# A change to a kernel

A Trainium2 kernel in Tile. Each change is traced through the code before it is run; then its result is given, and at the end why.

## The inputs

From the reference program:

~~~python
D_MODEL = 1024
BATCH = 1
SEQ = 2048
DEPTH = 1
CHUNK = 64
A_HEADS = 4
A_HEAD_DIM = 64
A_WIDTH = A_HEADS * A_HEAD_DIM
SGU_BLOCK = 128
B_WIDTH = 256
CONV_WIDTH = 31
C_HEADS = 8
C_HEAD_DIM = 64
C_WIDTH = C_HEADS * C_HEAD_DIM
DECAY_LORA = 64
ICLR_LORA = 64
MIX_WIDTH = A_WIDTH + B_WIDTH + C_WIDTH
PLE_DIM = 256
C_SHIFT_COLS = 3 * C_WIDTH + DECAY_LORA + ICLR_LORA
IN_COLS = 3 * A_WIDTH + 3 * B_WIDTH + C_SHIFT_COLS + C_WIDTH
RMS_EPS = 1e-6
LN_EPS = 1e-5
GN_EPS = 64e-5
DECAY_SCALE = math.exp(-0.5)
kernel_name = "hybrid_sgu_conformer_rwkv7_stream"
_drawn_inputs = setup_inputs
def setup_inputs(seed: int = 0) -> dict:
    key = jax.random.key(seed)
    ks = jax.random.split(key, 40)
    f32 = jnp.float32
    def nrm(k, shape, scale):
        return jax.random.normal(k, shape, f32) * scale
    def gain(k, shape):
        return 1.0 + 0.05 * jax.random.normal(k, shape, f32)
    L = DEPTH
    return {
        'x': nrm(ks[0], (BATCH, SEQ, D_MODEL), 1.0),
        'p': nrm(ks[1], (DEPTH, BATCH, SEQ, PLE_DIM), 1.0),
        'pre_norm_g': gain(ks[2], (L, D_MODEL)),
        'w_in': nrm(ks[3], (L, D_MODEL, IN_COLS), D_MODEL ** -0.5),
        'sgu_ln_g': gain(ks[4], (L, A_WIDTH)),
        'sgu_ln_b': nrm(ks[5], (L, A_WIDTH), 0.01),
        'sgu_w': nrm(ks[6], (L, A_HEADS, SGU_BLOCK, SGU_BLOCK), SGU_BLOCK ** -0.5),
        'sgu_b': 1.0 + nrm(ks[7], (L, A_HEADS, SGU_BLOCK), 0.1),
        'conv_w': nrm(ks[8], (L, CONV_WIDTH, B_WIDTH), CONV_WIDTH ** -0.5),
        'conv_b': nrm(ks[9], (L, B_WIDTH), 0.01),
        'conv_ln_g': gain(ks[10], (L, B_WIDTH)),
        'conv_ln_b': nrm(ks[11], (L, B_WIDTH), 0.01),
        'pw_w': nrm(ks[12], (L, B_WIDTH, B_WIDTH), B_WIDTH ** -0.5),
        'pw_b': nrm(ks[13], (L, B_WIDTH), 0.01),
        'shift_mu': jax.random.uniform(ks[14], (L, C_SHIFT_COLS), f32),
        'w0': nrm(ks[15], (L, C_WIDTH), 0.5),
        'w_up': nrm(ks[16], (L, DECAY_LORA, C_WIDTH), 0.5 * DECAY_LORA ** -0.5),
        'a0': nrm(ks[17], (L, C_WIDTH), 0.5),
        'a_up': nrm(ks[18], (L, ICLR_LORA, C_WIDTH), 0.5 * ICLR_LORA ** -0.5),
        'k_k': 0.85 + nrm(ks[19], (L, C_WIDTH), 0.05),
        'k_a': gain(ks[20], (L, C_WIDTH)),
        'r_k': nrm(ks[21], (L, C_HEADS, C_HEAD_DIM), 0.1),
        'lnx_g': gain(ks[22], (L, C_WIDTH)),
        'lnx_b': nrm(ks[23], (L, C_WIDTH), 0.01),
        'w_out': nrm(ks[24], (L, MIX_WIDTH, D_MODEL), MIX_WIDTH ** -0.5),
        'post_norm_g': gain(ks[25], (L, D_MODEL)),
        'ple_w': nrm(ks[26], (L, PLE_DIM, D_MODEL), PLE_DIM ** -0.5),
        'ple_gate_w': nrm(ks[27], (L, D_MODEL, D_MODEL), D_MODEL ** -0.5),
        'ple_gate_b': nrm(ks[28], (L, D_MODEL), 0.01),
    }
def setup_inputs(seed=0):
    import zlib
    import numpy as np
    out = dict(_drawn_inputs(seed))
    spreads = {}
    factors = {'sgu_ln_g': 4.287,
     'sgu_ln_b': 46.773,
     'conv_b': 8.0,
     'conv_ln_g': 4.609,
     'conv_ln_b': 59.558,
     'pw_b': 40.9,
     'k_k': 64.0,
     'lnx_b': 30.131,
     'ple_gate_b': 43.271,
     'sgu_b': 4.385,
     'w_up': 4.712,
     'k_a': 5.031,
     'lnx_g': 6.005}
    for name, (base, spread) in spreads.items():
        noise = np.random.default_rng([zlib.crc32(name.encode()), seed]).standard_normal(out[name].shape)
        drawn = base * np.exp(spread * noise) if base else spread * noise
        out[name] = __import__('jax').numpy.asarray(drawn.astype(out[name].dtype))
    for name, factor in factors.items():
        out[name] = (out[name] * factor).astype(out[name].dtype)
    return out
~~~

## The kernel

This version passes the check below. Parts that the changes do not touch are left out, as marked.

~~~python
import heapq
import math
from collections import defaultdict, deque
from contextlib import ExitStack
import concourse.bass as bass
import concourse.tile as tile
from concourse import mybir
from concourse.masks import make_identity
from concourse._compat import with_exitstack
F32 = mybir.dt.float32
F32R = mybir.dt.float32r
AF = mybir.ActivationFunctionType
ALU = mybir.AluOpType
AX = mybir.AxisListType
T = 2048
D = 1024
HT = 1024
DECAY = math.exp(-0.5)
RMS_EPS = 1e-6
LN_EPS = 1e-5
GN_EPS = 64e-5
V_PRE, V_MU, V_W0, V_A0, V_KK, V_KA, V_RK, V_LG, V_LB = 0, 8, 21, 25, 29, 33, 37, 41, 45
V_CB, V_CG, V_CBB, V_PB, V_SG, V_CW = 49, 51, 53, 55, 57, 59
V_N = 59 + 62
BUFS = {"L": 12, "mk": 8, "inv": 6, "w": 6, "jk": 1, "pg": 1, "ri": 1, "yc": 2, "yn": 1, "h": 2}
@with_exitstack
def hybrid_kernel(ctx, tc, x, x_t, w_in, vecs, wup, pw_w, sgu_wt, sgu_lnb, sgu_b,
                  w_out, post_g, p_t, ple_w, gate_w, gate_b, out):
    nc = tc.nc
    sb = ctx.enter_context(tc.tile_pool(name="sb", bufs=1))
    psp = ctx.enter_context(tc.tile_pool(name="ps", bufs=1, space=bass.MemoryType.PSUM))
    dr = ctx.enter_context(tc.tile_pool(name="dr", bufs=1, space=bass.MemoryType.DRAM))
    ab_s = dr.tile([4, 128, T], F32, name="ab_s")
    ar_s = dr.tile([32, 128, 4, 128], F32, name="ar_s")
    bk_s = dr.tile([32, 128, 4, 2, 64], F32, name="bk_s")
    v_s = dr.tile([T, 2, 4, 64], F32, name="v_s")
    bo_s = dr.tile([4, 128, T], F32, name="bo_s")
    sg_s = dr.tile([4, 128, T], F32, name="sg_s")
    mx_s = dr.tile([T, D], F32, name="mx_s")
    wo_s = dr.tile([8, 128, 2, 1024], F32, name="wo_s")
    w_s = dr.tile([29, 128, 2, 1024], F32, name="w_s")
    uid = [0]
    def nm(s):
        uid[0] += 1
        return f"{s}{uid[0]}"
    def new(tag, shape=(128, 1024), dt=F32):
        return sb.tile(list(shape), dt, tag=tag, bufs=BUFS[tag], name=nm(tag))
    def at(v):
        tc.cur_priority = int(v * 1000)
    def run(streams):
        heap = []
        for i, g in enumerate(streams):
            heapq.heappush(heap, (next(g), i, g))
        while heap:
            t, i, g = heapq.heappop(heap)
            at(t)
            try:
                heapq.heappush(heap, (next(g), i, g))
            except StopIteration:
                pass
    def zps():
        return psp.tile([128, 1024], F32, tag="z", bufs=2, name=nm("z"))
    def mps(shape=(128, 512), tag="m"):
        return psp.tile(list(shape), F32, tag=tag, bufs=2, name=nm(tag))
    epsr = sb.tile([128, 3], F32, name="epsr")
# ... lines 66 to 68 left out
    warm = sb.tile([128, 1], F32, name="warm")
    nc.scalar.activation(warm, epsr[:, 0:1], AF.Sqrt)
    ident = sb.tile([128, 128], F32, name="ident")
    make_identity(nc, ident)
    ones64 = sb.tile([128, 128], F32R, name="ones64")
    onesm = sb.tile([128, 128], F32R, name="onesm")
    mask = sb.tile([128, 128], F32, name="mask")
# ... lines 76 to 79 left out
    cen = sb.tile([128, 128], F32, name="cen")
# ... lines 81 to 93 left out
    unit = sb.tile([128, 62], F32, name="unit")
# ... lines 95 to 107 left out
    vc = sb.tile([128, V_N], F32, name="vc")
    nc.scalar.copy(vc, vps)
    om = sb.tile([128, 17], F32, name="om")
# ... lines 111 to 114 left out
    def col(i):
        return vc[:, i:i + 1]
# ... lines 117 to 121 left out
    def s_const():
# ... lines 123 to 131 left out
        for j in range(2):
            hi = slice(64 * j, 64 * j + 64)
            for lo in (0, 64):
                nc.scalar.copy(wup_h[lo:lo + 64, j], wup_t[hi])
            nc.gpsimd.tensor_tensor(out=wup_l[hi], in0=wup_t[hi], in1=wup_h[hi, j], op=ALU.subtract)
        nc.sync.dma_start(out=pw_t, in_=pw_w.rearrange("(k p) n -> p k n", p=128))
        yield 1.5
# ... lines 139 to 146 left out
    zl = sb.tile([128, 13], F32, name="zl")
    halo = sb.tile([128, 2, 30], F32, name="halo")
    nc.gpsimd.memset(halo, 0.0)
    pc = sb.tile([128, 32, 4], F32, name="pc")
    def rstd(dst, src, scale, eps_col, n):
        nc.scalar.activation(dst, src, AF.Sqrt, scale=scale, bias=epsr[:, eps_col:eps_col + 1])
        nc.vector.reciprocal(dst, dst)
    def norm_h(g):
        xt = []
        if g == 0:
            for i in range(4):
# ... lines 158 to 162 left out
                rs = sb.tile([128, 2], F32, tag="rs1", bufs=2, name=nm("rs"))
# ... lines 164 to 169 left out
        ssq = sb.tile([128, 4], F32, tag="ssq", bufs=2, name=nm("ssq"))
# ... lines 171 to 174 left out
        rs = sb.tile([128, 4], F32, tag="rs", bufs=2, name=nm("rs"))
# ... lines 176 to 183 left out
        for k2 in range(4):
# ... lines 185 to 188 left out
            xt += [xk[:, 0], xk[:, 1]]
        X[g] = (xt, rb[:, 1], nc.vector if g % 2 == 0 else nc.gpsimd)
    def parts(src, eng):
        hl = [new("mk", dt=F32R) for _ in range(2)]
        nc.scalar.copy(hl[0], src)
        eng.tensor_tensor(out=hl[1], in0=src, in1=hl[0], op=ALU.subtract)
        return hl
    def sums(ps, ones, hls, sl):
        n = 0
        for hl in hls:
            for t in hl:
                nc.tensor.matmul(ps, lhsT=ones, rhs=t[:, sl], start=(n == 0), stop=(n == 2 * len(hls) - 1))
                n += 1
    def recip(t):
        for g in range(4):
            nc.vector.reciprocal(t[:, g * 256:(g + 1) * 256], t[:, g * 256:(g + 1) * 256])
    def build_h(xr, t):
        h = new("h", (128, 2, 8, 512), F32R)
        if len(xr) == 4:
            for i, xi in enumerate(xr):
                sl = slice(i * 128, (i + 1) * 128)
                for b in range(2):
# ... lines 211 to 218 left out
                    nc.scalar.copy(h[:, 0, k4, sl], xb)
                    nc.vector.tensor_tensor(out=h[:, 1, k4, sl], in0=xb, in1=h[:, 0, k4, sl], op=ALU.subtract)
            return h
        xt, rb, eng = xr
        for k in range(8):
# ... lines 224 to 226 left out
            nc.vector.scalar_tensor_tensor(out=h[:, 1, k, :], in0=xt[k], scalar=col(V_PRE + k),
                                           in1=h[:, 0, k, :], op0=ALU.mult, op1=ALU.subtract)
        return h
    def load_w(*cts, tag="w"):
# ... lines 231 to 234 left out
        for wr, ct in zip(wrs, cts):
            ws = [new("w", dt=F32R) for _ in range(2)]
            nc.scalar.copy(ws[0], wr)
            nc.gpsimd.tensor_tensor(out=ws[1], in0=wr, in1=ws[0], op=ALU.subtract)
            for j in range(2):
                nc.sync.dma_start(out=w_s[ct, :, j], in_=ws[j].bitcast(F32))
            r.append(ws)
        return r if len(cts) > 1 else r[0]
    def again(ct):
        ws = [new("w", dt=F32R) for _ in range(2)]
        for j in range(2):
            nc.sync.dma_start(out=ws[j].bitcast(F32), in_=w_s[ct, :, j])
        return ws
    def gemm1(z, ws, h, g):
        n = 0
        for k in range(8):
            for a, b in ((0, 0), (0, 1), (1, 0)):
                nc.tensor.matmul(z[:, g * 512:(g + 1) * 512], lhsT=ws[a][:, k * 128:(k + 1) * 128],
                                 rhs=h[:, b, k, :], start=(n == 0), stop=(n == 23))
                n += 1
                yield 0.216
    def gemm(z, ws, h, g):
        for _ in gemm1(z, ws, h, g):
            pass
    def gemm_t(z, ws, h, first):
        def product(i, a, b, k, start, stop):
            nc.tensor.matmul(z[:, i * 256:(i + 1) * 256], lhsT=h[:, b, k, i * 128:(i + 1) * 128],
                             rhs=ws[k // 4][a][:, (k % 4) * 256:(k % 4 + 1) * 256], start=start, stop=stop)
        if first:
            for i in range(4):
                for n, (a, b) in enumerate(((0, 0), (0, 1), (1, 0))):
                    for k in range(8):
                        product(i, a, b, k, n == 0 and k == 0, n == 2 and k == 7)
            return
        for j in range(2):
            for k in range(8):
                for n, (i, a, b) in enumerate((i, a, b) for a, b in ((0, 0), (0, 1), (1, 0)) for i in (j, j + 2)):
                    product(i, a, b, k, k == 0 and n < 2, k == 7 and n > 3)
    def shift(j, half, z, tag="L"):
        o = new(tag)
        nc.scalar.activation(o, z, AF.Identity, scale=om[:, j:j + 1])
        nc.vector.scalar_tensor_tensor(out=o[:, 1:], in0=z[:, :HT - 1], scalar=col(V_MU + j), in1=o[:, 1:],
                                       op0=ALU.mult, op1=ALU.add)
        if half == 1:
            nc.vector.scalar_tensor_tensor(out=o[:, 0:1], in0=zl[:, j:j + 1], scalar=col(V_MU + j),
                                           in1=o[:, 0:1], op0=ALU.mult, op1=ALU.add)
        else:
            nc.scalar.copy(zl[:, j:j + 1], z[:, HT - 1:HT])
        return o
    def ch(t):
        return t.rearrange("p (c s) -> p c s", s=64)
    def split(dst_hi, dst_lo, src):
        nc.scalar.copy(dst_hi, src)
        nc.vector.tensor_tensor(out=dst_lo, in0=src, in1=dst_hi, op=ALU.subtract)
    ORDER = [2, 8, 3, 6, 24, 9, 7, 12, 16, 13, 20, 17, 21, 4, 14, 0, 18, 22, 15, 19, 5, 23, 1, 10, 11, 25, 26, 27, 28]
    NG = len(ORDER)
    NT = 6
    LORD = [2, 3] + [ct for ct in ORDER if ct not in (2, 3)]
    TG = {ct: i for i, ct in enumerate(ORDER)}
    W, Z, H, X = {}, {}, {}, {}
    XO = ((-1, -0.94, -0.92, -0.88, -0.86), (-0.84, -0.83, -0.82, -0.81, -0.8))
    def s_weights():
        for half in range(2):
            for n, ct in enumerate(LORD):
                if half == 0 and n < 3:
                    yield -0.95
                    if n == 0:
                        W[0, 2], W[0, 3] = load_w(2, 3, tag="inv")
                    elif n == 2:
                        yield -0.93
                        W[0, ct] = load_w(ct, tag="inv")
                elif half == 0:
                    yield n - 2.5
                    W[0, ct] = load_w(ct, tag="inv" if n == 2 else "w")
                elif n < NG - NT + 2:
                    yield NG + n - 2.5
                    W[1, ct] = again(ct)
    def s_wout():
        for k in range(8):
            yield NG + 14.3 + k
            wr = new("w")
            nc.sync.dma_start(out=wr, in_=w_out[k * 128:(k + 1) * 128, :])
            ws = [new("w", dt=F32R) for _ in range(2)]
            split(ws[0], ws[1], wr)
            for j in range(2):
                nc.sync.dma_start(out=wo_s[k, :, j], in_=ws[j].bitcast(F32))
    def s_x():
        for half in range(2):
            b0 = half * (NG - 3.5)
            for g in range(2):
                ng = norm_h(2 * half + g)
                for t in XO[g]:
                    yield b0 + t
                    next(ng, None)
    def s_gemm():
        for half in range(2):
            b0 = half * NG
            yield b0 - 0.79
            H[2 * half] = build_h(X[2 * half], b0 - 1)
            H[2 * half + 1] = build_h(X[2 * half + 1], b0 - 0.4)
            n = 0
            while n < (NG if half == 0 else NG - NT):
                two = half == 0 and n == NG - 2
                yield b0 + n
                cts = ORDER[n:n + 2] if two else ORDER[n:n + 1]
                for ct in cts:
                    Z[half, ct] = zps()
                if cts[0] in (2, 3):
                    gemm_t(Z[half, cts[0]], [W[half, 2], W[half, 3]], H[2 * half + cts[0] - 2],
                           half == 0 and cts[0] == 2)
                    n += 1
                    continue
                for g in range(2):
                    at(b0 + n + (g if two else 0))
                    for ct in cts:
                        gemm(Z[half, ct], W[half, ct], H[2 * half + g], g)
                n += len(cts)
    def s_lora(half, st):
        b0 = half * NG
        yield b0 + TG[24] + 0.1
        zz = Z[half, 24]
# ... lines 356 to 359 left out
        for j, tag in enumerate(("pg", "mk")):
            wa = new(tag, dt=F32R)
            hi, lo = slice(64 * j, 64 * j + 64), slice(64 - 64 * j, 128 - 64 * j)
            nc.scalar.copy(wa[hi], o[hi])
            nc.gpsimd.tensor_tensor(out=wa[lo], in0=o[hi], in1=wa[hi], op=ALU.subtract)
            st["wa"].append(wa)
    def s_conv(half, ct, st):
        b0 = half * NG
        yield b0 + TG[8 + ct] + 0.1
        at(b0 + TG[8 + ct] - 5)
# ... lines 370 to 386 left out
    def s_prep(half, p, st):
        b0 = half * NG
        t0 = half * HT
        yield b0 + TG[12 + p] - 0.6
# ... lines 391 to 424 left out
        for g in range(2):
            sp = mps()
            sums(sp, ones64, [hl], slice(g * 512, (g + 1) * 512))
            nc.vector.tensor_scalar(out=rn[:, g * 512:(g + 1) * 512], in0=sp, scalar1=1e-12, scalar2=None,
                                    op0=ALU.max)
        nc.scalar.activation(rn, rn, AF.Sqrt)
        recip(rn)
# ... lines 432 to 478 left out
    def silu_c(half, p):
        sg = new("pg")
        nc.scalar.activation(sg, Z[half, 25 + p], AF.Silu)
        nc.sync.dma_start(out=sg_s[p, :, half * HT:half * HT + HT], in_=sg)
    def s_silu(half):
        for p in range(4):
            b = half * NG + TG[25 + p]
            yield b + 0.1
            at(b - 5)
            silu_c(half, p)
    def s_sgu(half, st):
        b0 = half * NG
        t0 = half * HT
        vn = [new("mk", (128, 4, 256)) for _ in range(2)]
        mv = sb.tile([128, 8, 2], F32, tag="mv", bufs=2, name=nm("mv"))
        for g in range(2):
# ... lines 495 to 497 left out
            rs2 = sb.tile([128, 4], F32, tag="rs2", bufs=2, name=nm("rs2"))
            for i in range(4):
                bst = sb.tile([128, 6], F32, tag="st", bufs=4, name=nm("st"))
# ... lines 501 to 503 left out
            for i in range(4):
                nc.vector.tensor_scalar(out=vn[g][:, i, :], in0=zv[:, i, :], scalar1=mv[:, 4 * g + i, 0:1],
                                        scalar2=rs2[:, i:i + 1], op0=ALU.subtract, op1=ALU.mult)
        for ct in range(2):
            yield b0 + TG[4 + ct] + 0.1
# ... lines 509 to 530 left out
    def s_pw(half, st):
        b0 = half * NG
        t0 = half * HT
        yield b0 + NG - 8.5
        cv = [st["cv", ct] for ct in range(2)]
        hls = [parts(c, nc.vector) for c in cv]
        for g in range(2):
# ... lines 538 to 540 left out
            for ct in range(2):
                nc.vector.tensor_tensor(out=cv[ct][:, sl], in0=cv[ct][:, sl], in1=mp, op=ALU.subtract)
        yield b0 + NG - 7.6
        hls = []
        for ct in range(2):
# ... lines 546 to 549 left out
        for g in range(2):
# ... lines 551 to 553 left out
            nc.scalar.activation(rb[:, sl], vp, AF.Sqrt, bias=epsr[:, 1:2])
        yield b0 + NG - 7.0
        recip(rb)
        for ct in range(2):
            nc.vector.tensor_tensor(out=cv[ct], in0=cv[ct], in1=rb, op=ALU.mult)
            nc.scalar.activation(cv[ct], cv[ct], AF.Silu, scale=col(V_CG + ct), bias=col(V_CBB + ct))
        if half == 0:
            for ct in range(2):
# ... lines 562 to 564 left out
                for _ in pw_out(half, ct, st):
                    pass
    def pw_in(half, ct, st):
        st["gb", ct] = gb = new("pg")
        nc.scalar.activation(gb, Z[half, 10 + ct], AF.Silu)
    def pw_out(half, ct, st):
        gb = st["gb", ct]
        for g in range(2):
            sl = slice(g * 512, (g + 1) * 512)
            pp = mps(tag="c" if half == 0 else "m")
            for k in range(2):
                nc.tensor.matmul(pp, lhsT=pw_t[:, k, ct * 128:(ct + 1) * 128], rhs=st["cv", k][:, sl],
                                 start=(k == 0), stop=(k == 1))
            yield 1.72
            nc.vector.scalar_tensor_tensor(out=gb[:, sl], in0=pp, scalar=col(V_PB + ct), in1=gb[:, sl],
                                           op0=ALU.add, op1=ALU.mult)
        nc.sync.dma_start(out=ab_s[2 + ct, :, half * HT:half * HT + HT], in_=gb)
    S = []
    S += [s_weights(), s_wout(), s_x(), s_gemm(), s_silu(0), s_const()]
    for half in range(2):
        st = {}
        S += [s_lora(half, st), s_conv(half, 0, st), s_conv(half, 1, st)]
        S += [s_prep(half, p, st) for p in range(4)]
        S += [s_sgu(half, st), s_pw(half, st)]
    run(S)
    P2 = 2 * NG - NT
    wo = []
    def load_wo(b):
        wo.append(new("h", (128, 2, 4, 1024), F32R))
        for k in range(4):
            nc.sync.dma_start(out=wo[-1][:, :, k, :].bitcast(F32), in_=wo_s[4 * b + k])
    def tail():
        cts = ORDER[NG - NT:]
        for n, ct in enumerate(cts[:-2]):
            z = Z[1, ct] = zps()
            for g in range(2):
                yield from gemm1(z, W[1, ct], H[2 + g], g)
            if ct < 12:
                pw_in(1, ct - 10, st)
                yield from pw_out(1, ct - 10, st)
            else:
                silu_c(1, ct - 25)
            if n + 2 < NT:
                W[1, cts[n + 2]] = again(cts[n + 2])
        for ct in cts[-2:]:
            Z[1, ct] = zps()
        for g in range(2):
            for ct in cts[-2:]:
                yield from gemm1(Z[1, ct], W[1, ct], H[2 + g], g)
                if g == 1:
                    silu_c(1, ct - 25)
            load_wo(g)
        pg.append(new("pg"))
        nc.sync.dma_start(out=pg[0], in_=post_g.partition_broadcast(128))
    fq = deque()
    now = [0]
    forced = defaultdict(list)
    dq = deque()
    spent = [0.0]
    DB = 3.3
    def use(t):
        spent[0] += t
    def dve(t):
        while dq and t > 0:
            try:
                c = next(dq[0])
                t -= c
                use(c)
            except StopIteration:
                dq.popleft()
    def mix(gens, budget=0.0):
        done = owed = 0.0
        for g in gens:
            for c in g:
                owed += MIX * c
                if owed > 0.4:
                    for c in pad(owed):
                        done += c
                        owed -= c
        for _ in pad(budget - done):
            pass
    def fill(budget):
        at(P2 + 0.4 * now[0])
        spent[0] = 0.0
        dve(0.5)
        mix([g for k in sorted(forced) if k <= now[0] for g in forced.pop(k)], budget)
        dve(DB - spent[0])
        now[0] += 1
    def pad(t):
        f = now[0]
        while fq and t > 0 and fq[0][0] <= f:
            try:
                c = next(fq[0][1])
                t -= c
                yield c
            except StopIteration:
                fq.popleft()
    def wait(t):
        yield from pad(t)
    def hot():
        at(P2 + 0.4 * now[0] - 8)
    def load_chunk(u, s, i):
        if i == 0:
            u.update({"mk": [], "ar2": new("L", (128, 2, 4, 128)), "bk2": new("L", (128, 2, 4, 128))})
            u["ar"] = [u["ar2"][:, j] for j in range(2)]
            u["bk"] = [u["bk2"][:, j] for j in range(2)]
        c = 2 * s + i
        nc.sync.dma_start(out=u["ar"][i], in_=ar_s[c])
        nc.sync.dma_start(out=u["bk"][i], in_=bk_s[c].rearrange("p q k s -> p q (k s)"))
    def load_v(u, s):
        c = 2 * s
        uv2 = new("L", (128, 2, 2, 256))
        for par in range(2):
            lo = 64 * par
            if c == 0:
                nc.gpsimd.memset(uv2[lo:lo + 64, 0, par, :], 0.0)
            lo = 64 - lo
            for k in range(2):
                nc.sync.dma_start(out=uv2[lo:lo + 64, k, par, :],
                                  in_=v_s[(c + k) * 64:(c + k + 1) * 64, par].rearrange("t q d -> t (q d)"))
        u["uv"] = [uv2[:, 0], uv2[:, 1]]
    def scores(u, s, i, tag="m"):
        if i == 0:
            if s % 2 == 0:
                B[s // 2] = {"g": new("inv", (128, 2, 16, 32)), "mk": [], "ar": []}
            u["b"] = B[s // 2]
        g = u["b"]
        ci = 2 * (s % 2) + i
        ar, bk = u["ar"][i], u["bk"][i]
        mk = new("mk", (128, 2, 4, 128))
        u["mk"].append(mk)
        g["mk"].append(mk)
        g["ar"].append(ar)
        sp = [mps((128, 4, 128), t) for t in ("m", tag)]
        for p in range(4):
# ... lines 700 to 703 left out
        yield 1.0
        use(1.25)
        for par in range(2):
            nc.vector.tensor_tensor(out=mk[:, par], in0=sp[par],
                                    in1=mask.unsqueeze(1).to_broadcast([128, 4, 128]), op=ALU.mult)
        for q in range(4):
            par, s0 = q // 2, 32 * (q % 2)
            nc.scalar.copy(g["g"][32 * q:32 * q + 32, 0, 4 * ci:4 * ci + 4, :],
                           mk[32 * q:32 * q + 32, par, :, s0:s0 + 32])
    def turn(u, i):
        bk = u["bk"][i]
        tp = mps((128, 4, 128))
        for p in range(4):
            nc.tensor.transpose(tp[:, p, :], bk[:, p, :], ident)
        yield 0.45
        nc.scalar.copy(bk, tp)
    def inverse(g):
        tl, tn = g["g"][:, 0], g["g"][:, 1]
        w2 = new("inv", (128, 2, 16, 32))
        tmp, td = w2[:, 0], w2[:, 1]
        g["z"], g["td"], g["tn"] = tmp, td, tn
        ml = new("inv", (128, 32, 32))
        g["tt"] = tt = new("inv", (128, 16, 64))
        for q in (1, 3):
            nc.gpsimd.memset(tt[32 * q:32 * q + 32, :, 0:32], 0.0)
        for ci in range(4):
            for par in range(2):
                lo = 64 * par
                mk, ar = g["mk"][ci], g["ar"][ci]
                nc.gpsimd.tensor_copy(out=tt[lo:lo + 32, 4 * ci:4 * ci + 4, 32:64], in_=mk[lo:lo + 32, par, :, 32:64])
                nc.gpsimd.tensor_copy(out=mk[lo:lo + 64, par, :, 0:64], in_=ar[lo:lo + 64, :, 0:64])
        def work():
            nc.vector.transpose(out=ml.rearrange("l t s -> l (t s)"),
                                in_=tl.rearrange("p c t -> p t c").unsqueeze(2).to_broadcast([128, 32, 2, 16]))
            yield 2.0
            nc.vector.tensor_copy(out=tl, in_=tinit)
            yield 0.5
            for m in range(31, 0, -1):
                j0 = m // 2
                b = 14 if j0 >= 12 else 12 if j0 >= 8 else 10 if j0 >= 4 else 8
                rows = [(lo, hi, o) for lo, hi, o in ((max(b, j0), 16, 0), (j0, b, 8)) if lo < hi]
                for lo, hi, o in rows:
                    n = hi - lo
                    nc.vector.tensor_tensor(out=tmp[:, o:o + n, :m], in0=tl[:, lo:hi, m:m + 1].to_broadcast([128, n, m]),
                                            in1=ml[:, m, :m].unsqueeze(1).to_broadcast([128, n, m]), op=ALU.mult)
                    yield 0.15
                for lo, hi, o in rows:
                    n = hi - lo
                    nc.vector.tensor_tensor(out=tl[:, lo:hi, :m], in0=tl[:, lo:hi, :m], in1=tmp[:, o:o + n, :m],
                                            op=ALU.add)
                    yield 0.15
            nc.vector.transpose(out=td.rearrange("p c (j d) -> p j d c", d=2), in_=tl.rearrange("l j s -> l (j s)"))
            yield 1.0
            nc.vector.transpose(out=tn.rearrange("p c t -> p (c t)"), in_=td.rearrange("p c t -> p (c t)"))
            for q in range(4):
                s0 = 32 * (q % 2)
                nc.scalar.copy(tt[32 * q:32 * q + 32, :, s0:s0 + 32], td[32 * q:32 * q + 32])
            yield 0.7
        dq.append(work())
    def below1(g):
        dve(1e9)
        tn, tt, zs = g["tn"], g["tt"], g["z"]
        zp = mps((128, 16, 32))
        for cp in range(16):
            for par in range(2):
                lo = 64 * par
                nc.tensor.matmul(zp[lo + 32:lo + 64, cp, :], lhsT=tt[lo:lo + 32, cp, 32:64],
                                 rhs=tn[lo:lo + 32, cp, :], start=True, stop=True, tile_position=(lo, lo + 32))
        for par in range(2):
            lo = 64 * par + 32
            nc.scalar.copy(zs[lo:lo + 32], zp[lo:lo + 32])
        yield 1.0
    def below2(g):
        zs, td, tt = g["z"], g["td"], g["tt"]
        tp = mps((128, 16, 32))
        for cp in range(16):
            for par in range(2):
                lo = 64 * par
                nc.tensor.matmul(tp[lo:lo + 32, cp, :], lhsT=zs[lo + 32:lo + 64, cp, :],
                                 rhs=td[lo + 32:lo + 64, cp, :], start=True, stop=True, tile_position=(lo + 32, lo))
        for par in range(2):
            lo = 64 * par
            nc.scalar.copy(tt[lo:lo + 32, :, 32:64], tp[lo:lo + 32])
        yield 1.0
    def chain(s, u, i, state, yc):
        c = 2 * s + i
        ar, uv, mk, bt = u["ar"][i], u["uv"][i], u["mk"][i], u["bk"][i]
        hot()
        rs = mps((128, 2, 4, 64), tag="c")
        rp, sp = rs[:, 0], rs[:, 1]
        for p in range(4):
            for par in range(2):
# ... lines 796 to 799 left out
        nc.vector.tensor_copy(out=rc, in_=rp.rearrange("p q d -> p (q d)"))
        fill(BUD)
        hot()
        uy = mps((128, 2, 4, 64), tag="c")
# ... lines 804 to 817 left out
        nc.scalar.copy(uv[64:128, 1, :], up[64:128].rearrange("p q d -> p (q d)"))
        fill(BUD)
        hot()
        st2 = ring[:, 2 + (c + 1) % 2]
# ... lines 822 to 830 left out
                nc.tensor.matmul(yp[lo:lo + 64, p, :], lhsT=uv[:, par, p * 64:(p + 1) * 64],
                                 rhs=mk[:, par, p, 64:128], start=False, stop=True, skip_group_check=True)
        if c < 31:
            sv = st2.rearrange("p (q d) -> p q d", d=64)
            decay = pc[:, c, :].unsqueeze(2).to_broadcast([128, 4, 64])
            nc.vector.tensor_tensor(out=sv, in0=sp, in1=state.rearrange("p (q d) -> p q d", d=64), op=ALU.add)
            nuv = u["uv"][1] if i == 0 else U[s + 1]["uv"][0]
            for par in range(2):
                hi = slice(64 * par, 64 * par + 64)
                nc.vector.tensor_tensor(out=nuv[hi, par, :].rearrange("p (q d) -> p q d", d=64), in0=sv[hi],
                                        in1=decay[hi], op=ALU.mult)
            nc.gpsimd.tensor_tensor(out=sv, in0=sv, in1=decay, op=ALU.mult)
        nc.scalar.copy(yc[:, :, 64 * i:64 * i + 64], yp)
        fill(BUD)
        return st2
    F = {}
    def norm1(t, yc):
        yn = new("yn", (128, 512))
        yk = mps()
        for p in range(4):
            nc.tensor.matmul(yk[:, p * 128:(p + 1) * 128], lhsT=yc[:, p, :], rhs=cen, start=True, stop=True)
        yield 0.86
        nc.scalar.activation(yn, yk, AF.Square)
        dve(1.2)
        use(1.5)
        grs = sb.tile([128, 8], F32, tag="grs", bufs=2, name=nm("grs"))
        yh = yn.rearrange("t (h d) -> t h d", d=64)
        nc.vector.tensor_reduce(out=grs, in_=yh, op=ALU.add, axis=AX.X)
        nc.scalar.activation(grs, grs, AF.Sqrt, scale=1.0 / 64.0, bias=epsr[:, 2:3])
        dve(0.7)
        nc.vector.reciprocal(grs, grs)
        nc.vector.tensor_tensor(out=yh, in0=yk.rearrange("t (h d) -> t h d", d=64),
                                in1=grs.unsqueeze(2).to_broadcast([128, 8, 64]), op=ALU.mult)
        tsl = slice(t * 128, (t + 1) * 128)
        bs = new("w", (128, 2, 4, 128))
        nc.sync.dma_start(out=bs[:, 0], in_=bo_s[:, :, tsl].rearrange("q p t -> p q t"))
        nc.sync.dma_start(out=bs[:, 1], in_=sg_s[:, :, tsl].rearrange("q p t -> p q t"))
        oc = new("w", (128, 8, 128))
        nc.sync.dma_start(out=oc[:, 0:4, :], in_=ab_s[:, :, tsl].rearrange("q p t -> p q t"))
        F[t] = (yn, bs, oc)
    def norm2(t):
        yn, bs, oc = F[t]
        yt = mps((128, 4, 128))
        for p in range(4):
            nc.tensor.transpose(yt[:, p, :], yn[:, p * 128:(p + 1) * 128], ident)
        yield 0.43
        dve(0.4)
        use(1.1)
        for p in range(4):
            nc.vector.scalar_tensor_tensor(out=oc[:, 4 + p, :], in0=yt[:, p, :], scalar=col(V_LG + p),
                                           in1=bs[:, 0, p], op0=ALU.mult, op1=ALU.add)
        nc.gpsimd.tensor_tensor(out=oc[:, 4:8, :], in0=oc[:, 4:8, :], in1=bs[:, 1], op=ALU.mult)
        oT = [new("w", (128, 8, 128), F32R) for _ in range(2)]
        nc.scalar.copy(oT[0], oc)
        nc.gpsimd.tensor_tensor(out=oT[1], in0=oc, in1=oT[0], op=ALU.subtract)
        F[t] = oT
    def outgemm(t):
        tsl = slice(t * 128, (t + 1) * 128)
        oT = F[t]
        mx = zps()
        for k in range(8):
            for nh in range(2):
                for n, (a, b) in enumerate(((0, 0), (0, 1), (1, 0))):
                    nc.tensor.matmul(mx[:, nh * 512:(nh + 1) * 512], lhsT=oT[a][:, k, :],
                                     rhs=wo[k // 4][:, b, k % 4, nh * 512:(nh + 1) * 512],
                                     start=(k == 0 and n == 0), stop=(k == 7 and n == 2))
                    yield 0.216
        jk = new("jk")
        sq = sb.tile([128, 1], F32, tag="sq1", bufs=2, name=nm("sq"))
        nc.scalar.activation(jk, mx, AF.Square, accum_out=sq)
        nc.scalar.activation(sq, sq, AF.Sqrt, scale=1.0 / D, bias=epsr[:, 0:1])
        def scaled():
            nc.vector.reciprocal(sq, sq)
            nc.scalar.activation(jk, mx, AF.Copy, scale=sq)
            nc.sync.dma_start(out=mx_s[tsl, :], in_=jk)
        forced[now[0] + 1].insert(0, call(scaled))
    gw, gbt = {}, []
    def load_gate(k):
        if k == 10:
            gbb = new("L")
            nc.sync.dma_start(out=gbb, in_=gate_b.partition_broadcast(128))
            gbt.append(gbb)
            return
        if k == 4:
            gw["h"] = new("h", (128, 2, 4, 1024), F32R)
        if 4 <= k < 8:
            hl = [gw["h"][:, j, k - 4, :] for j in range(2)]
        else:
            hl = [new("mk" if k == 8 or k == 9 and j == 0 else "L", dt=F32R) for j in range(2)]
        wr = new("w")
        src = gate_w[k * 128:(k + 1) * 128, :] if k < 8 else ple_w[(k - 8) * 128:(k - 7) * 128, :]
        nc.sync.dma_start(out=wr, in_=src)
        gw[k] = hl
        gw["r", k] = wr
    def split_gate(k):
        if k < 10:
            use(1.25)
            split(gw[k][0], gw[k][1], gw.pop(("r", k)))
    G = {}
    def gate_in(i):
        tsl = slice(i * 128, (i + 1) * 128)
        x2 = new("inv")
        nc.sync.dma_start(out=x2, in_=mx_s[tsl, :])
        xi = new("inv")
        nc.sync.dma_start(out=xi, in_=x[tsl, :])
        pt = new("yn", (128, 2, 128))
        nc.sync.dma_start(out=pt, in_=p_t.rearrange("(k p) t -> p k t", p=128)[:, :, tsl])
        G[i] = (x2, xi, pt)
    def gate_x2(i):
        x2, xi, pt = G[i]
        nc.gpsimd.tensor_tensor(out=x2, in0=x2, in1=pg[0], op=ALU.mult)
        nc.vector.tensor_tensor(out=x2, in0=x2, in1=xi, op=ALU.add)
        pT = new("yc", (128, 2, 2, 128), F32R)
        split(pT[:, 0], pT[:, 1], pt)
        xT = [new("w", (128, 8, 128), F32R) for _ in range(2)]
        G[i] = (x2, pT, xT)
    def gate_tr(i):
        x2, pT, xT = G[i]
        for b in range(2):
            tp = mps((128, 4, 128))
            for k in range(4):
                nc.tensor.transpose(tp[:, k, :], x2[:, (4 * b + k) * 128:(4 * b + k + 1) * 128], ident)
            nc.scalar.copy(xT[0][:, 4 * b:4 * b + 4, :], tp)
            nc.vector.tensor_tensor(out=xT[1][:, 4 * b:4 * b + 4, :], in0=tp,
                                    in1=xT[0][:, 4 * b:4 * b + 4, :], op=ALU.subtract)
    def gate_mm(i):
        tsl = slice(i * 128, (i + 1) * 128)
        x2, pT, xT = G.pop(i)
        gbb = gbt[0]
        gz = zps()
        ot = new("inv")
        blocks = (range(4), range(4, 8)) if i == 0 else (range(8),)
        pps = []
        def pp_mm(nh):
            pp = mps(tag="c")
            pps.append(pp)
            n = 0
            for k in range(2):
                for a, b in ((0, 0), (0, 1), (1, 0)):
                    nc.tensor.matmul(pp, lhsT=pT[:, a, k, :], rhs=gw[8 + k][b][:, nh * 512:(nh + 1) * 512],
                                     start=(n == 0), stop=(n == 5))
                    n += 1
                    yield 0.216
        def tail_out(sl, z, pp):
            nc.vector.tensor_tensor(out=ot[:, sl], in0=z, in1=gbb[:, sl], op=ALU.add)
            nc.scalar.activation(ot[:, sl], ot[:, sl], AF.Sigmoid)
            nc.vector.tensor_tensor(out=ot[:, sl], in0=pp, in1=ot[:, sl], op=ALU.mult)
            nc.vector.tensor_tensor(out=ot[:, sl], in0=ot[:, sl], in1=x2[:, sl], op=ALU.add)
        for ks in blocks:
            last = ks[-1] == 7
            for nh in range(2):
                if ks[0] == 0:
                    yield from pp_mm(nh)
                w = 256 if i == 15 and nh == 1 else 512
                for c0 in range(512 * nh, 512 * nh + 512, w):
                    sl = slice(c0, c0 + w)
                    z = mps()[:, 0:w] if c0 == 768 else gz[:, sl]
                    for k in ks:
                        for n, (a, b) in enumerate(((0, 0), (0, 1), (1, 0))):
                            nc.tensor.matmul(z, lhsT=xT[a][:, k, :], rhs=gw[k][b][:, sl],
                                             start=(k == 0 and n == 0), stop=(k == 7 and n == 2))
                            yield 0.216
                    if last:
                        tail_out(sl, z, pps[nh][:, c0 % 512:c0 % 512 + w])
                        if i == 15:
                            nc.sync.dma_start(out=out[tsl, sl], in_=ot[:, sl])
            if not last:
                yield None
        if i < 15:
            nc.sync.dma_start(out=out[tsl, :], in_=ot)
    NS = 16
    BUD = 1.9
    MIX = 0.7
    U = [{} for _ in range(NS + 1)]
    B = {}
    def call(fn, *a):
        def g():
            fn(*a)
            return
            yield
        return g()
    pg = []
    with tc.manual_schedule(engines={mybir.EngineType.PE}):
        at(P2)
        ring = new("ri", (128, 4, 256))
        state = ring[:, 2]
        nc.gpsimd.memset(state, 0.0)
        for s in range(4):
            for i in range(2):
                load_chunk(U[s], s, i)
            if s == 0:
                load_v(U[0], 0)
        with tc.manual_schedule(engines={mybir.EngineType.DVE}):
            tl = tail()
            fq.append((0, tl))
            def go(t, *gens):
                at(P2)
                dve(0.5)
                mix(gens, t)
                dve(t - 0.5)
            go(9.75)
            for s in range(2):
                for i in range(2):
                    go(2.1, scores(U[s], s, i, "c"))
            inverse(B[0])
            for s in range(2):
                for i in range(2):
                    go(1.0, turn(U[s], i))
            for i in range(2):
                go(2.1, scores(U[2], 2, i, "c"))
                go(1.0, turn(U[2], i))
            go(12.0)
            go(1.7, below1(B[0]))
            go(1.1, below2(B[0]))
            for s in range(NS):
                f = now[0]
                at(P2 + 0.4 * f)
                if s + 1 < NS:
                    forced[f + 2].append(call(load_v, U[s + 1], s + 1))
                even = s % 2 == 0
                if s + 3 < NS:
                    un = U[s + 3]
                    forced[f + (0 if even else 1)].append(scores(un, s + 3, 0))
                    forced[f + (1 if even else 3)].append(scores(un, s + 3, 1))
                    if even:
                        forced[f + 1].append(call(inverse, B[s // 2 + 1]))
                    forced[f + (3 if even else 2)].append(turn(un, 0))
                    forced[f + (5 if even else 4)].append(turn(un, 1))
                if not even and s + 1 < NS:
                    forced[f + 5].append(below1(B[s // 2 + 1]))
                    forced[f + 6].append(below2(B[s // 2 + 1]))
                if s + 4 < NS:
                    un = U[s + 4]
                    forced[f + 3].append(call(load_chunk, un, s + 4, 0))
                    forced[f + 4].append(call(load_chunk, un, s + 4, 1))
                if s == NS - 2:
                    for n, k in enumerate((8, 9, 10, 0, 1, 2, 3)):
                        forced[f + 1 + n].append(call(load_gate, k))
                        forced[f + 2 + n].append(call(split_gate, k))
                    forced[f + 8].append(call(gate_in, 0))
                    forced[f + 10].append(call(gate_x2, 0))
                    forced[f + 12].append(call(gate_tr, 0))
                yc = new("yc", (128, 4, 128))
                for i in range(2):
                    state = chain(s, U[s], i, state, yc)
                f = now[0]
                forced[f + s % 2 * 2].append(norm1(s, yc))
                forced[f + 2 + s % 2 * 2].append(norm2(s))
                fq.append((f + (3 if s >= NS - 3 else 5) + s % 2 * 2, outgemm(s)))
                U[s].clear()
        P3 = P2 + 0.4 * now[0]
        gates = [gate_mm(0)]
        def upto(g):
            for c in g:
                if c is None:
                    return
        fill(BUD)
        while fq and fq[0][0] <= now[0] + 3:
            fill(BUD)
        now[0] += 1
        fill(0)
        upto(gates[0])
        now[0] += 4
        while fq or forced:
            fill(BUD)
        for k in range(4, 8):
            load_gate(k)
            split_gate(k)
        for i in range(16):
            at(P3 + 1.4 * i)
            g = gates[0] if i == 0 else gate_mm(i)
            for n, _ in enumerate(g):
                if n == 2 and i < 15:
                    gate_in(i + 1)
                    gate_x2(i + 1)
                if n == (18 if i == 0 else 36) and i < 15:
                    gate_tr(i + 1)
_TC = dict(schedule_with_timeline_sim=True)
_NAMES = ["x", "x_t", "w_in", "vecs", "wup", "pw_w", "sgu_wt", "sgu_lnb", "sgu_b",
          "w_out", "post_g", "p_t", "ple_w", "gate_w", "gate_b"]
def _layout(i):
    import numpy as np
    def c(a):
        return np.ascontiguousarray(a)
    def rows(a):
        return np.reshape(a, (-1, 128))
    vecs = np.concatenate(
        [rows(i[n]) for n in ("pre_norm_g", "shift_mu", "w0", "a0", "k_k", "k_a", "r_k", "lnx_g", "lnx_b",
                              "conv_b", "conv_ln_g", "conv_ln_b", "pw_b", "sgu_ln_g", "conv_w")], 0)
    w = i["w_in"][0].reshape(8, 128, 29, 128).transpose(2, 1, 0, 3).reshape(29, 128, 1024)
# ... lines 1121 to 1138 left out
def kernel(**inputs):
# ... lines 1140 to 1145 left out
    for name in _NAMES:
        a = laid[name]
        arrays[f"in_{name}_dram"] = a
        args.append(nc.dram_tensor(f"in_{name}_dram", a.shape, mybir.dt.from_np(a.dtype), kind="ExternalInput").ap())
    args.append(nc.dram_tensor("out_0_dram", (T, D), F32, kind="ExternalOutput").ap())
# ... lines 1151 to 1155 left out
~~~

## The check

Each version is built for the chip and then run in the instruction-level simulator with its race detector on. The run must end, and the outputs must be finite and agree with the reference within bounds. A version can fail by a data race, a semaphore race, a deadlock, NaN or inf, wrong values, a read of memory that it has not written, or a refusal by the build. The simulator fills memory that was never written with NaN and refuses most reads of bytes that still belong to an earlier tile. Tile gives a tile its slot at its first write; tiles of one tag take their slots in the order in which the code first writes them, while other ready work may be reordered; a deadlock over slots is found when the kernel is built.

## Change 1, to the kernel above

~~~diff
--- before.py
+++ after.py
@@ -311,7 +311,7 @@
                     W[1, ct] = again(ct)
     def s_wout():
         for k in range(8):
-            yield NG + 14.3 + k
+            yield NG + 2.3 + 1.5 * k
             wr = new("w")
             nc.sync.dma_start(out=wr, in_=w_out[k * 128:(k + 1) * 128, :])
             ws = [new("w", dt=F32R) for _ in range(2)]
@@ -621,7 +621,7 @@
     forced = defaultdict(list)
     dq = deque()
     spent = [0.0]
-    DB = 3.3
+    DB = (3.0, 3.0, 2.3)
     def use(t):
         spent[0] += t
     def dve(t):
@@ -645,16 +645,18 @@
             pass
     def fill(budget):
         at(P2 + 0.4 * now[0])
+        budget = max(budget, sum(q[2] for q in fq if q[0] <= now[0]) / 9)
         spent[0] = 0.0
         dve(0.5)
         mix([g for k in sorted(forced) if k <= now[0] for g in forced.pop(k)], budget)
-        dve(DB - spent[0])
+        dve(DB[now[0] % 3] - spent[0])
         now[0] += 1
     def pad(t):
         f = now[0]
         while fq and t > 0 and fq[0][0] <= f:
             try:
                 c = next(fq[0][1])
+                fq[0][2] -= c
                 t -= c
                 yield c
             except StopIteration:
@@ -746,12 +748,12 @@
                     n = hi - lo
                     nc.vector.tensor_tensor(out=tmp[:, o:o + n, :m], in0=tl[:, lo:hi, m:m + 1].to_broadcast([128, n, m]),
                                             in1=ml[:, m, :m].unsqueeze(1).to_broadcast([128, n, m]), op=ALU.mult)
-                    yield 0.15
+                    yield 0.135
                 for lo, hi, o in rows:
                     n = hi - lo
                     nc.vector.tensor_tensor(out=tl[:, lo:hi, :m], in0=tl[:, lo:hi, :m], in1=tmp[:, o:o + n, :m],
                                             op=ALU.add)
-                    yield 0.15
+                    yield 0.135
             nc.vector.transpose(out=td.rearrange("p c (j d) -> p j d c", d=2), in_=tl.rearrange("l j s -> l (j s)"))
             yield 1.0
             nc.vector.transpose(out=tn.rearrange("p c t -> p (c t)"), in_=td.rearrange("p c t -> p (c t)"))
@@ -869,20 +871,26 @@
         nc.sync.dma_start(out=oc[:, 0:4, :], in_=ab_s[:, :, tsl].rearrange("q p t -> p q t"))
         F[t] = (yn, bs, oc)
     def norm2(t):
+        while fq and fq[0][3] <= t - 2:
+            for _ in pad(0.3):
+                pass
         yn, bs, oc = F[t]
         yt = mps((128, 4, 128))
         for p in range(4):
             nc.tensor.transpose(yt[:, p, :], yn[:, p * 128:(p + 1) * 128], ident)
         yield 0.43
         dve(0.4)
-        use(1.1)
+        use(1.7)
         for p in range(4):
             nc.vector.scalar_tensor_tensor(out=oc[:, 4 + p, :], in0=yt[:, p, :], scalar=col(V_LG + p),
                                            in1=bs[:, 0, p], op0=ALU.mult, op1=ALU.add)
-        nc.gpsimd.tensor_tensor(out=oc[:, 4:8, :], in0=oc[:, 4:8, :], in1=bs[:, 1], op=ALU.mult)
+        nc.vector.tensor_tensor(out=oc[:, 4:8, :], in0=oc[:, 4:8, :], in1=bs[:, 1], op=ALU.mult)
         oT = [new("w", (128, 8, 128), F32R) for _ in range(2)]
         nc.scalar.copy(oT[0], oc)
-        nc.gpsimd.tensor_tensor(out=oT[1], in0=oc, in1=oT[0], op=ALU.subtract)
+        def low():
+            use(1.2)
+            nc.vector.tensor_tensor(out=oT[1], in0=oc, in1=oT[0], op=ALU.subtract)
+        forced[now[0] + 1].insert(0, call(low))
         F[t] = oT
     def outgemm(t):
         tsl = slice(t * 128, (t + 1) * 128)
@@ -999,7 +1007,7 @@
         if i < 15:
             nc.sync.dma_start(out=out[tsl, :], in_=ot)
     NS = 16
-    BUD = 1.9
+    BUD = 1.7
     MIX = 0.7
     U = [{} for _ in range(NS + 1)]
     B = {}
@@ -1022,7 +1030,7 @@
                 load_v(U[0], 0)
         with tc.manual_schedule(engines={mybir.EngineType.DVE}):
             tl = tail()
-            fq.append((0, tl))
+            fq.append([0, tl, 48 * 0.216 * NT, -1])
             def go(t, *gens):
                 at(P2)
                 dve(0.5)
@@ -1076,7 +1084,7 @@
                 f = now[0]
                 forced[f + s % 2 * 2].append(norm1(s, yc))
                 forced[f + 2 + s % 2 * 2].append(norm2(s))
-                fq.append((f + (3 if s >= NS - 3 else 5) + s % 2 * 2, outgemm(s)))
+                fq.append([f + (3 + s % 2 * 2 if s >= NS - 3 else 7), outgemm(s), 48 * 0.216, s])
                 U[s].clear()
         P3 = P2 + 0.4 * now[0]
         gates = [gate_mm(0)]
~~~

### Trace

1. Hunks.
 - `s_wout` times move from `NG + 14.3 + k` to `NG + 2.3 + 1.5 * k`; this touches tag `w` (6 slots) and `wo_s`.
 - `DB` becomes a tuple indexed by `now[0] % 3`; this changes how much inverse work each `fill` emits.
 - `fill` raises its budget from `q[2]`; `pad` decrements `fq[0][2]`.
 - The inverse yields go from 0.15 to 0.135.
 - `norm2` gains a drain loop over `fq`. Its product moves from gpsimd to vector, and the write of `oT[1]` moves to vector inside `low`, deferred by one fill.
 - `BUD` goes from 1.9 to 1.7.
 - `fq` entries become 4-element lists, and the outgemm start time changes.

2. Does the earlier `s_wout` tangle tag `w` in the first phase? At `NG+2.3` the heap has already emitted the gemm at n=2, the last user of `W[1,2]` and `W[1,3]`. `wr` dies at `split`, and each `ws` dies at its store. No gemm needs a `wo` tile except through slot order, and each holder of a slot is a gemm emitted earlier or the gemm of an earlier `again`. Later `again` calls only wait for these short-lived tiles. Closed by `split(ws[0], ws[1], wr)` and the stores after it.

3. Can the drain loop spin for ever while the Python code builds? `pad` yields nothing if `fq[0][0] > now[0]`. norm2(t) runs at fill 6t+8 (even t) or 6t+10 (odd t). outgemm(t-2) becomes eligible at 6(t-1)+7 = 6t+1 at the latest, and the tail at 0. Every entry with `fq[0][3] <= t - 2` is eligible. For t=0 the test is -1 <= -2, false, so nothing drains there. For t=1 the tail is drained completely.

4. Is `oT[1]` written before outgemm reads it? `low` goes to index 0 of `forced[now[0] + 1]`. For s=13, norm2 runs at f+4, `low` at f+5, and outgemm is eligible at f+5. `low` comes first in `mix` and makes no yield before its write, so it precedes `pad`. Emission order holds.

5. Are `w` slots available when `low` writes `oT[1]` for t=0? The write now sits on the vector engine inside `manual_schedule(engines={mybir.EngineType.DVE})`, so everything later on that queue waits behind it. The tail's `cts` are 10, 11, 25, 26, 27, 28. `again` has loaded 27 and 28 once ct 26 is done, at tail matmul 192. From then the live `w` tiles are W27 (2) and W28 (2). norm1(0) at fill 6 adds `bs` and `oc`, which makes six. norm2(0) at fill 8 frees `bs` after its vector product, and `oT[0]` takes that slot. `oc` is still read by `low` itself. So `oT[1]` needs a W27 tile to die.
 The last pair runs g=0: 27 (193-216), 28 (217-240), then g=1: 27 (241-264), 28. `gemm1` uses (0,0), (0,1), (1,0) per k, so `ws[0]` of 27 dies at matmul 263 and `ws[1]` at 264.

6. How far is the tail by then? A count of gemm yields of 0.216 follows, with four `yield 1.72` from `pw_out`.
 - `go(9.75)`: 46.
 - First scores: `pad(.7)` takes 47 and 48 and one 1.72. Second: the other 1.72, then `pad(.38)` takes two, giving 50. Third and fourth: 10 each, giving 70.
 - Four turns of 5: 90.
 - scores(2,0): 4, then 2, then a 1.72, giving 96. Its turn takes the last 1.72.
 - scores(2,1): 106. Turn: 111.
 - `go(12.0)`: 56, giving 167. below1: 8, giving 175. below2: 6, giving 181.
 
 `q[2]` is 62.208 - 39.096 - 6.88 = 16.23, and over 9 it is 1.80. Fill 0, with scores, takes 4+5 = 9, giving 190. Afterwards 14.29/9 = 1.59 is below `BUD`, so 1.7 applies and each fill takes 8, also when split by `owed`: scores 4+4; norm1 3+5; norm2 plus turn at fill 8, 0.301+0.315=0.616, 3+5. After fill 8 the count is 190+64 = 254; after fill 9 it is 262.
 The lines left out of `scores` sit inside `for p in range(4)`. They are taken to hold the matmuls without a yield of their own, since the visible `yield 1.0` closes that loop; this is the one assumption in the count.

7. Fill 9's `mix` issues, on the vector queue, `low` first, then the mask products of scores(4,1), because s=1 puts `scores(un, s + 3, 1)` at f+3 = 9. On TensorE it issues the score matmuls into two `m` tiles, then tail matmuls up to 262. Neither W27 tile is dead by then: 263 is not yet issued.

8. Can TensorE reach 263 without the vector queue moving past `low`? After fill 9 the chain issues the `uy` matmuls; `rc` was copied on vector before fill 9, so the printed dependency does not stop them (some chain lines are left out). Next is fill 10, whose `mix` begins with `turn(un, 1)` at f+4 = 10. It takes `tp = mps((128, 4, 128))`, tag `m`, two buffers. Both are held by the scores tiles of fill 9, which are read by `nc.vector.tensor_tensor(out=mk[:, par], in0=sp[par], ...)`, behind `low`. TensorE is also in manual order, so the transposes of `turn` stand before matmul 263.

9. The cycle is therefore: `low` waits for a `w` slot; the slot waits for tail matmul 263; that stands behind the transposes of `turn(4,1)`; those wait for an `m` slot; that slot waits for a mask product; the mask product stands behind `low`. Under the old code the subtract was on gpsimd, so the mask products did not queue behind it, and `BUD` 1.9 gave 9 matmuls per fill, past 264 by then. The new drain loop does not help at t=0, as step 3 shows.

10. Remaining places. The vector product on `oc[:, 4:8, :]` has SBUF operands at partition 0, which is legal. `F32R` output on vector already occurs in `split`. `DB[now[0] % 3]` only moves emission of inverse work, and `below1` forces the rest with `dve(1e9)`.

11. Weighing: data order and values hold in the places traced. The slot cycle at fills 9 and 10 follows from two fixed queue orders and does not depend on timing. The margin is narrow (262 emitted against 263 needed), so a hidden yield would change it. The expected outcome is a slot deadlock found when the kernel is built.

Verdict before the run: it deadlocks (chance of passing: 14 in 100).

### Result

The version deadlocked.

~~~text
DeadlockException: Deadlock detected!
Tile h699_6247 (needed by I-6248, InstDMACopy from kernel.py::595) is waiting for a slot of tag 'h' of pool 'sb' (bufs=2); all of that tag's slots are held by h346_2839, h672_5908.
Tile w675_5973 (needed by I-6009, InstTensorTensor from kernel.py::892) is waiting for a slot of tag 'w' of pool 'sb' (bufs=6); all of that tag's slots are held by w631_5341, w632_5342, w646_5571, w647_5572, w666_5864, w674_5972.
Tile m685_6058 (needed by I-6059, InstMatmult from kernel.py::719) is waiting for a slot of tag 'm' of pool 'ps' (bufs=2); all of that tag's slots are held by m680_6011, m681_6012.
Tile L713_6376 (needed by I-6378, InstDMACopy from kernel.py::674) is waiting for a slot of tag 'L' of pool 'sb' (bufs=12); all of that tag's slots are held by L583_4903, L584_4908, L585_4909, L586_4914, L587_4915, L653_5633, L656_5680, L657_5681, L676_5975, L682_6031, L683_6032, L710_6346.
If the tiles on a line above must be live at the same time, raise bufs= for their tag or give some of them another tag.
  line 1159, in kernel: with tile.TileContext(nc, **_TC) as tc:
~~~

## Trying a fix

Steps 5 to 9 found it: `w675_5973` is `oT[1]`, which `low` writes in I-6009 at line 892, and `m685_6058` is the tile of the transposes at line 719, blocked by `m680_6011` and `m681_6012`. A repair must emit the tail before `norm2(0)`; its drain excludes t=0.

~~~diff
--- before.py
+++ after.py
@@ -872,5 +872,5 @@
         F[t] = (yn, bs, oc)
     def norm2(t):
-        while fq and fq[0][3] <= t - 2:
+        while fq and fq[0][3] <= max(t - 2, -1):
             for _ in pad(0.3):
                 pass
~~~

At t=0 the bound becomes -1, so the whole tail stands on TensorE before the transposes of `norm2(0)`, and every W27 and W28 reader precedes `low` without needing it. Later bounds are unchanged. The live count then stays at six `w` tiles; the tightest place is `low` for t=15, which waits only for `outgemm(14)`. The risk is a left-out chain line or the `w` tiles of the gate loads, a modest one. Chance of passing: 80 in 100.

The patched version passed the check.

The run confirms that draining the tail at t=0 removes the deadlock; the forecast's tightest place was not tested alone, and the patched version was not run on a chip. The patch cures the fault with more order than needed: "must emit the tail" is too strong, since by the trace's count matmul 263 ahead of the fill 10 transposes already frees the slot that `low` waits for. By count, 42 more tail matmuls now precede the transposes of `norm2(0)`, giving up their spread over fills 8 and later. A drain at the start of `low` could also serve; neither smaller repair was run.

## Why change 1 failed

The rule comes from the code and the message: a slot wait on a queue of fixed order is safe only if nothing that the slot's release needs, by data, by a slot or by the order of its own queue, waits on work queued behind that wait. The `h` and `L` lines fit consequences; `load_wo(1)`, for instance, follows the tail's last matmul. Before the change the subtract stood on gpsimd, so mask products did not queue behind it, and `BUD = 1.9` gave 271 matmuls by then.

On a chip. The build stops while the instructions are being ordered, so no program exists and nothing reaches a chip.

The trace in hindsight. Steps 5 to 9 decided it, and the message names the same `w` and `m` waits. The recount agrees: 181 before fill 0, 190 after it, 254 after fill 8, 262 after fill 9; last uses at 263 and 264; 271 under the old budget. Step 6 assumed that the left-out lines of `scores` hold no yield. The message does not print the count, but h672 is named between w666 and w674, which fits `load_wo(0)` falling between fills 6 and 8. Step 8 left some `chain` lines open; the message names `m685_6058`, the tile of the transposes at line 719, as the one waiting for a slot, so the blockage at `turn` stands. The patched version passed with `s_wout` at its new times, in line with step 2.

To carry over. When a change moves a tile's first write onto a manually ordered queue, or issues the readers that free its tag later, list that tag's slot holders and check that the last reader of one neither needs work queued behind the write nor stands, on its own ordered queue, behind an instruction that does. Test a drain condition at its first index.
